# A change to a kernel

A Trainium2 kernel in Tile. Each change is traced through the code before it is run; then its result is given, and at the end why.

## The inputs

From the reference program:

~~~python
D_MODEL = 1024
BATCH = 1
SEQ = 1024
DEPTH = 1
HEAD_DIM = 64
DIFF_HEADS = 4
DIFF_WIDTH = DIFF_HEADS * 2 * HEAD_DIM
NSA_HEADS = 8
NSA_KV_HEADS = 2
NSA_GROUP = NSA_HEADS // NSA_KV_HEADS
NSA_WIDTH = NSA_HEADS * HEAD_DIM
NSA_KV_WIDTH = NSA_KV_HEADS * HEAD_DIM
CMP_BLOCK = 32
CMP_STRIDE = 16
CMP_HIDDEN = 128
SEL_BLOCK = 64
SEL_TOPN = 16
WINDOW = 512
N_GATES = 3 * NSA_HEADS
Q_BLOCK = 128
SEL_Q_BLOCK = 32
MIX_WIDTH = DIFF_WIDTH + NSA_WIDTH
D_FF = -(-8 * D_MODEL // (3 * 256)) * 256
N_ALIBI = DIFF_HEADS + NSA_HEADS
LN_EPS = 1e-5
RMS_EPS = 1e-5
NEG_INF = -1e30
DEEPNORM_ALPHA = (2.0 * DEPTH) ** 0.25
DEEPNORM_BETA = (8.0 * DEPTH) ** -0.25
OFF_DQ = 0
OFF_DK = OFF_DQ + DIFF_WIDTH
OFF_DV = OFF_DK + DIFF_WIDTH
OFF_NQ = OFF_DV + DIFF_WIDTH
OFF_CK = OFF_NQ + NSA_WIDTH
OFF_CV = OFF_CK + NSA_KV_WIDTH
OFF_SK = OFF_CV + NSA_KV_WIDTH
OFF_SV = OFF_SK + NSA_KV_WIDTH
OFF_WK = OFF_SV + NSA_KV_WIDTH
OFF_WV = OFF_WK + NSA_KV_WIDTH
N_IN = OFF_G + N_GATES
~~~

The reference program's inputs, by name, type and shape:

~~~text
x: float32 [1, 1024, 1024]
w_in: float32 [1, 1024, 2840]
diff_lq1: float32 [1, 64]
diff_lk1: float32 [1, 64]
diff_lq2: float32 [1, 64]
diff_lk2: float32 [1, 64]
diff_subln_g: float32 [1, 128]
cmp_pe_k: float32 [1, 32, 64]
cmp_w1_k: float32 [1, 2048, 128]
cmp_w2_k: float32 [1, 128, 64]
cmp_pe_v: float32 [1, 32, 64]
cmp_w1_v: float32 [1, 2048, 128]
cmp_w2_v: float32 [1, 128, 64]
w_out: float32 [1, 1024, 1024]
ln1_g: float32 [1, 1024]
ln1_b: float32 [1, 1024]
w_gate: float32 [1, 1024, 2816]
w_up: float32 [1, 1024, 2816]
w_down: float32 [1, 2816, 1024]
ln2_g: float32 [1, 1024]
ln2_b: float32 [1, 1024]
~~~

## The kernel

This version passes the check below. Parts that the changes do not touch are left out, as marked.

~~~python
import math
from contextlib import ExitStack
import numpy as np
import concourse.bass as bass
import concourse.tile as tile
from concourse import mybir
from concourse.masks import make_identity
from concourse._compat import with_exitstack
F32 = mybir.dt.float32
F32R = mybir.dt.float32r
AF = mybir.ActivationFunctionType
ALU = mybir.AluOpType
AX = mybir.AxisListType
P = 128
T = 1024
DM = 1024
NB = T // P
KT = DM // P
DFF = 2816
NF = DFF // P
NCMP = 63
NC = NCMP + 1
WIN_BLOCKS = 5
FILL_LATER = 2000
BIG = 1.0e30
ALPHA = float(np.float32(2.0 ** 0.25))
LAM_INIT = 0.8 - 0.6 * math.exp(-0.3 * 0)
SLOPES = [float(v) for v in (2.0 ** (-8.0 * (np.arange(12) + 1) / 12)).astype(np.float32)]
EPS = 1e-5
@with_exitstack
def layer_kernel(ctx: ExitStack, tc: tile.TileContext, xT, x, w_t, w_vg, w_dv, lam_in, subln,
                 pe, w1, w2, w_out, ln1, w_gate, w_up, w_down, ln2, out):
    nc = tc.nc
    const = ctx.enter_context(tc.tile_pool(name="const", bufs=1))
    big = ctx.enter_context(tc.tile_pool(name="big", bufs=8))
    slots = ctx.enter_context(tc.tile_pool(name="slots", bufs=1))
    psum = ctx.enter_context(tc.tile_pool(name="psum", bufs=1, space=bass.MemoryType.PSUM))
    dram = ctx.enter_context(tc.tile_pool(name="dram", bufs=1, space=bass.MemoryType.DRAM))
    def ps_s():
        return psum.tile([P, 512], F32, tag="S", name="psS", bufs=2)
    def ps_t():
        return psum.tile([P, 512], F32, tag="T", name="psT", bufs=3)
    def ps_o():
        return psum.tile([P, 512], F32, tag="O", name="psO", bufs=1)
    def ps_m():
        return psum.tile([P, 512], F32, tag="M", name="psM", bufs=2)
    def slot(n, dt=F32R, wide=False):
        w = 1024 + NC if n in (0, 6) else 1024
        t = slots.tile([P, w], dt, tag=f"slot{n}", name=f"slot{n}", bufs=1)
        return t if wide or w == 1024 else t[:, :1024]
    def w_tile(dt=F32R):
        return slots.tile([P, 1024], dt, tag="w", name="w", bufs=5)
    mix_d = dram.tile([NB, P, KT, P], F32, name="mix_d")
    wo_d = dram.tile([2, 4, P, 1024], F32, name="wo_d")
    x1_d = dram.tile([NB, P, DM], F32, name="x1_d")
    a_d = dram.tile([NF // 2, 7, P, 512], F32, name="a_d")
    t_d = dram.tile([NF // 2, 7, P, 512], F32, name="t_d")
    def split(src, hi, lo, l_eng="dve"):
        nc.scalar.copy(hi, src)
        eng = nc.vector if l_eng == "dve" else nc.gpsimd
        eng.tensor_sub(lo, src, hi.bitcast(F32))
    def load_split(src, hi, lo, n=1024, l_eng="dve", land=None, pieces=1):
        raw = land or w_tile(F32)
        for k in range(pieces):
            cs = slice(k * n // pieces, (k + 1) * n // pieces)
            nc.sync.dma_start(raw[:, cs], src[:, cs])
            split(raw[:, cs], hi[:, cs], lo[:, cs], l_eng)
        return hi, lo
    def load_split_here(src, hi, lo, l_eng="dve", order=(0,)):
        n = 1024 // len(order)
        for k in order:
            raw = lo[:, k * n:(k + 1) * n].bitcast(F32)
            nc.sync.dma_start(raw, src[:, k * n:(k + 1) * n])
            split(raw, hi[:, k * n:(k + 1) * n], lo[:, k * n:(k + 1) * n], l_eng)
        return hi, lo
    def w_tiles():
        lo = w_tile()
        return w_tile(), lo
    def big_tile(dt=F32R):
        return big.tile([P, 2, 1024], dt, tag="big", name="big")
    def big_tiles():
        t = big_tile()
        return [t[:, 0, :], t[:, 1, :]]
    def mm3(acc, ah, al, bh, bl, first, last, more=False):
        nc.tensor.matmul(acc, lhsT=ah, rhs=bh, start=first, stop=False, skip_group_check=more)
        nc.tensor.matmul(acc, lhsT=ah, rhs=bl, start=False, stop=False, skip_group_check=more)
        nc.tensor.matmul(acc, lhsT=al, rhs=bh, start=False, stop=last, skip_group_check=more)
    ident = const.tile([P, P], F32, name="ident")
    make_identity(nc, ident)
    mhalf = const.tile([P, 8], F32, name="mhalf")
    nc.gpsimd.memset(mhalf, -0.5)
    def rsqrt(dst, src, eng=nc.gpsimd):
        n = src.shape[-1]
        eng.tensor_scalar(dst, src, EPS, None, op0=ALU.add)
        nc.gpsimd.tensor_tensor(dst, dst, mhalf[:, :n], op=ALU.pow)
    xs = {}
    def load_x(hf, kp, pieces=1):
        xs[hf, kp] = load_split(xT[hf, kp], *big_tiles(), land=slot((0, 1, 6, 7)[kp], F32), pieces=pieces)
    def x_at(k, t0, n):
        hf, c = divmod(t0, 512)
        c += (k % 2) * 512
        return [v[:, c:c + n] for v in xs[hf, k // 2]]
    with ExitStack() as ctx_a:
        pa = ctx_a.enter_context(tc.tile_pool(name="pa", bufs=1))
        def small(shape, tag, bufs, dt=F32):
            return pa.tile(shape, dt, tag=tag, name=tag, bufs=bufs)
        def proj_rows(parts, n, i, ps, mm3=mm3):
            for wh, wl, k0, nk in parts:
                for kk in range(nk):
                    k = k0 + kk
                    mm3(ps[:, :n], *x_at(k, i * P, P), wh[:, kk * n:(kk + 1) * n], wl[:, kk * n:(kk + 1) * n],
                        k == 0, k == KT - 1)
                    yield 0.33
        def move(dst, src):
            nc.sync.dma_start(dst.bitcast(F32), src.bitcast(F32))
        def evac_k(out):
            def f(hf, ps):
                cs = slice(hf * 512, (hf + 1) * 512)
                for g in range(2):
                    own = slice(g * 64, g * 64 + 64)
                    other = slice(64 - g * 64, 128 - g * 64)
                    nc.scalar.copy(out[g][own, cs], ps[own])
                    nc.vector.tensor_sub(out[g][other, cs], ps[own], out[g][own, cs].bitcast(F32))
            return f
        def evac_q(q, scale, ps):
            nc.scalar.activation(q[0][:, 0:512], ps, AF.Copy, scale=scale)
            nc.vector.scalar_tensor_tensor(q[0][:, 512:1024], ps, scale, q[0][:, 0:512].bitcast(F32),
                                           op0=ALU.mult, op1=ALU.subtract)
            move(q[1][0:64, :], q[0][64:128, :])
            move(q[1][64:128, :], q[0][64:128, :])
            move(q[0][64:128, :], q[0][0:64, :])
        w2s = const.tile([P, 2, 64], F32, name="w2s")
        pes = const.tile([P, 2, 16], F32, name="pes")
        vcc = [const.tile([P, P], F32R, name=f"vcc{g}") for g in range(2)]
# ... lines 135 to 180 left out
        def evac_c(A):
            def f(hf, ps):
                for g in range(2):
                    src = ps[g * 64:g * 64 + 64]
                    c0 = hf * 512
                    nc.scalar.copy(A[g][0:64, c0:c0 + 512], src)
                    if hf == 0:
                        nc.vector.tensor_copy(A[g][64:128, 0:511], src[:, 1:512])
                    else:
                        nc.vector.tensor_copy(A[g][64:128, 511:1023], src)
            return f
        dsel = pa.tile([P, 1024], F32, tag="dsel", name="dsel", bufs=1)
        dwin = pa.tile([P, 640], F32, tag="dwin", name="dwin", bufs=1)
        dcmp = pa.tile([P, NC + 56], F32, tag="dcmp", name="dcmp", bufs=1)
        qscale = pa.tile([P, 12], F32, tag="qscale", name="qscale", bufs=1)
        valid = pa.tile([P, 8], F32, tag="valid", name="valid", bufs=1)
        lam = pa.tile([P, 4], F32, tag="lam", name="lam", bufs=1)
        g08 = pa.tile([P, 1], F32, tag="g08", name="g08", bufs=1)
        gates = pa.tile([P, 8, 24], F32, tag="gates", name="gates", bufs=1)
# ... lines 200 to 231 left out
        def q_of(qt, i, a):
            q = qt[1 + i // 4][a]
            c = (i % 4) * P
            return q[:, c:c + P], q[:, 512 + c:512 + c + P]
        def streamed(cols, n=1):
            return n * max(0.105, cols / 2400 + 0.0125)
        def row_ops(cols, n):
            return n * 0.24 + 0.00104 * cols
        marks, passed = [], [None]
        def proj_mm3(*args):
            n = passed[0]
            if n is None or len(marks) <= n:
                mm3(*args)
            else:
                with tc.issue_after(marks[-1 - n]):
                    mm3(*args)
        def scores(q, k, k0, width, dist, slope, m, t, cmp=None):
# ... lines 249 to 253 left out
            for h in range(n):
# ... lines 255 to 264 left out
                m1 = m if h == n - 1 else pa.tile([P, 1], F32, tag="m0", name="m0", bufs=4)
# ... lines 266 to 270 left out
        def t_tiles(width):
            if width <= 512:
                t = pa.tile([P, 1024], F32, tag="t", name="t", bufs=6)
                return [t[:, 0:512], t[:, 512:1024]]
            return [pa.tile([P, 1024], F32, tag="t", name="t", bufs=6) for _ in range(2)]
        def exps(t, width, m, r):
            nc.scalar.activation(t[:, :width], t[:, :width], AF.Exp, bias=m, scale=-1.0, accum_out=r)
        def pt_tile(dt=F32R):
            return pa.tile([P, 1024], dt, tag="pt", name="pt", bufs=3)
        def transposed_whole(srcs):
            tp = ps_t()
            for n, s in enumerate(srcs):
                nc.tensor.transpose(tp[:, n * P:(n + 1) * P], s, ident)
            w = len(srcs) * P
            pt = pt_tile(F32)
            nc.scalar.copy(pt[:, :w], tp[:, :w])
            return pt
        def transposed(srcs, rows=P):
            tp = ps_t()
            for n, s in enumerate(srcs):
                nc.tensor.transpose(tp[:rows, n * P:(n + 1) * P], s, ident)
            w = len(srcs) * P
            pt = pt_tile().rearrange("p (h n) -> p h n", h=2)
            if rows == P:
                split(tp[:, :w], pt[:, 0, :w], pt[:, 1, :w])
            else:
                nc.scalar.copy(pt[0:rows, 0, :w], tp[0:rows, :w])
                nc.vector.tensor_sub(pt[rows:2 * rows, 0, :w], tp[0:rows, :w], pt[0:rows, 0, :w].bitcast(F32))
            return pt
        def nsa_units(p, qt, K, V):
# ... lines 301 to 304 left out
            def make(i, kind):
# ... lines 306 to 309 left out
                def front():
# ... lines 311 to 314 left out
                    if kind == 0:
                        pc = pa.tile([P, 2, NC], F32, tag="pc", name="pc", bufs=3)
# ... lines 317 to 427 left out
        def proj_steps(w, hf, done):
            ps = ps_m()
            for k in range(KT):
                ks = slice(k * P, (k + 1) * P)
                proj_mm3(ps, w[0][:, ks], w[1][:, ks], *x_at(k, hf * 512, 512), k == 0, k == KT - 1)
                yield 0.65
            done(hf, ps)
        def k_fill(n, where, out, halves=(0, 1)):
            def steps():
                if 0 in halves:
                    out.extend([slot(m) for m in where])
                    out.append(load_split(w_t[n], *w_tiles(), l_eng="pool", pieces=2))
                for hf in halves:
                    yield from proj_steps(out[2], hf, evac_k(out))
                    there.add((n, hf))
            return steps, 5.2 * len(halves)
        def q_tile():
            return pa.tile([P, 1024], F32R, tag="q", name="q", bufs=4)
        def q_fill(n, hf, qt, tiles=w_tiles):
            def steps():
                if hf == 0:
                    qt.append(load_split(w_t[n], *tiles(), l_eng="pool", pieces=2))
                w = qt[0]
                def done(_, ps):
                    q = [q_tile() for _ in range(2)]
                    evac_q(q, qscale[:, n - 4:n - 3], ps)
                    qt.append(q)
                yield from proj_steps(w, hf, done)
                there.add((n, hf))
            return steps, 5.2
        dv_parts = {}
        def dv_fill(pair, where, out, blocks, tiles):
            def steps():
                if pair not in dv_parts:
                    dv_parts[pair] = [(*load_split(w_dv[pair, :, kk, :], *tiles(kk), l_eng="pool", pieces=2), 4 * kk, 4)
                                      for kk in range(2)]
                parts = dv_parts[pair]
                for i in blocks:
                    if i % 4 == 0:
                        out.append(slot(where[i // 4], F32))
                    ps = ps_m()
                    yield from proj_rows(parts, 256, i, ps, proj_mm3)
                    nc.scalar.copy(out[i // 4][:, (i % 4) * 256:(i % 4 + 1) * 256], ps[:, :256])
                    there.add(("v", pair, i))
            return steps, 2.61 * len(blocks)
        acc, wo, lnp = [None] * NB, {}, []
        def wo_copy(nh):
            def steps():
                for kp in range(KT // 2):
                    nc.sync.dma_start(wo_d[nh, kp], w_out[nh, kp])
                    yield 0.0
            return steps, 0.0
        def wo_fill(nh):
            def steps():
                for kp in range(KT // 2):
                    wo[nh, kp] = load_split_here(wo_d[nh, kp], *big_tiles(), l_eng="pool", order=(0, 1))
                yield 0.0
            return steps, 0.0
        mix_rows = {}
        def out_start(i):
            acc[i] = slot((8, 9, 10, 11, 4, 2, 3, 5)[i], F32)
            nc.sync.dma_start(acc[i], x[i * P:(i + 1) * P, :])
            mix_rows[i] = load_split_here(mix_d[i].rearrange("p k t -> p (k t)"), *w_tiles(),
                                           "dve" if i < 4 else "pool", order=(1, 0))
        def out_half(i, nh, ps):
            m = mix_rows[i]
            cs = slice(nh * 512, (nh + 1) * 512)
            for k in (4, 5, 6, 7, 0, 1, 2, 3):
                ks = slice(k * P, (k + 1) * P)
                ws = slice((k % 2) * 512, (k % 2 + 1) * 512)
                w = wo[nh, k // 2]
                mm3(ps, m[0][:, ks], m[1][:, ks], w[0][:, ws], w[1][:, ws], k == 4, k == 3)
                yield 0.65
            nc.vector.scalar_tensor_tensor(acc[i][:, cs], acc[i][:, cs], ALPHA, ps, op0=ALU.mult, op1=ALU.add)
        def norm1(i, **kw):
            layer_norm(acc[i], **kw)
            nc.sync.dma_start(x1_d[i], acc[i])
        def out_fill(i, normed):
            def steps():
                out_start(i)
                for nh in range(2):
                    yield from out_half(i, nh, ps_m())
                if normed:
                    norm1(i)
            return steps, 10.4
        def norm_params(src, after=None):
            lnp[:] = [slot(0, F32), slot(1, F32)]
            if after is not None:
                not_before(after, *lnp)
            for n in range(2):
                nc.sync.dma_start(lnp[n], src[n].unsqueeze(0).to_broadcast([P, DM]))
        def layer_norm(y, store=None, vector_only=False, st=None):
            if st is None:
                st = norm_stats(y, None, 1)
                norm_stats(y, st, 0)
            mv = const.tile([P, 4], F32, tag="mv", name="mv", bufs=2)
            nc.vector.bn_aggr(mv[:, 0:2], st)
            rsqrt(mv[:, 2:3], mv[:, 1:2], nc.vector if vector_only else nc.gpsimd)
            if vector_only:
                for hf in range(2):
                    cs = slice(hf * 512, (hf + 1) * 512)
                    nc.vector.scalar_tensor_tensor(y[:, cs], y[:, cs], mv[:, 0:1], lnp[0][:, cs],
                                                   op0=ALU.subtract, op1=ALU.mult)
                    nc.vector.scalar_tensor_tensor(y[:, cs], y[:, cs], mv[:, 2:3], lnp[1][:, cs],
                                                   op0=ALU.mult, op1=ALU.add)
                    if store is not None:
                        nc.sync.dma_start(store[:, cs], y[:, cs])
                return
            nc.vector.tensor_scalar(mv[:, 3:4], mv[:, 0:1], mv[:, 2:3], -1.0, op0=ALU.mult, op1=ALU.mult)
            nc.scalar.activation(y, y, AF.Identity, bias=mv[:, 3:4], scale=mv[:, 2:3])
            nc.gpsimd.tensor_mul(y, y, lnp[0])
            nc.vector.tensor_add(y, y, lnp[1])
            if store is not None:
                nc.sync.dma_start(store, y)
        def norm_stats(y, st, hf):
            if st is None:
                st = const.tile([P, 2, 6], F32, tag="st", name="st", bufs=4)
            nc.vector.bn_stats(st[:, hf, :], y[:, hf * 512:(hf + 1) * 512])
            return st
        def ln_fill(rows):
            def steps():
                norm_params(ln1)
                for i in rows:
                    norm1(i)
                yield 0.0
            return steps, 0.0
        def t_tile(dt=F32R):
            return pa.tile([P, 1024], dt, tag="t", name="t", bufs=6)
        warm = ps_o()
        for _ in range(8):
            nc.tensor.matmul(warm[:, :P], lhsT=ident, rhs=ident, start=True, stop=True)
        xs[0, 0], raw_x = big_tiles(), slot(0, F32)
        w3 = [w_tiles(), w_tiles(), (t_tile(), t_tile())]
        raw_w = [w_tile(F32), slot(8, F32), slot(9, F32)]
        def piece(src, raw, t, k, l_eng="dve"):
            cs = slice(k * 512, (k + 1) * 512)
            nc.sync.dma_start(raw[:, cs], src[:, cs])
            split(raw[:, cs], t[0][:, cs], t[1][:, cs], l_eng)
        piece(xT[0, 0], raw_x, xs[0, 0], 0)
        for n in range(3):
            piece(w_t[n], raw_w[n], w3[n], 0)
        piece(xT[0, 0], raw_x, xs[0, 0], 1)
        load_x(0, 1, 2)
        for n in range(3):
            piece(w_t[n], raw_w[n], w3[n], 1, "pool" if n else "dve")
        for hf in range(2):
            for kp in range(KT // 2):
                if hf or kp > 1:
                    load_x(hf, kp)
        nc.sync.dma_start(w2s, w2)
        nc.sync.dma_start(pes, pe)
        masks()
        A = [[t_tile(F32) for _ in range(2)] for _ in range(2)]
        KC, K = [slot(0, wide=True)], []
        K.append([KC[0][:, NC:], slot(1)])
        evacs = (evac_c(A[0]), evac_c(A[1]), evac_k(K[0]))
        for hf in range(2):
            ps3 = [f() for f in (ps_s, ps_m, ps_t)]
            for k in range(KT):
                ks = slice(k * P, (k + 1) * P)
                for n in range(3):
                    mm3(ps3[n], w3[n][0][:, ks], w3[n][1][:, ks], *x_at(k, hf * 512, 512), k == 0, k == KT - 1)
            for n in range(3):
                evacs[n](hf, ps3[n])
        qn = [[] for _ in range(4)]
        qd = [[] for _ in range(4)]
        kd = [[] for _ in range(4)]
        vd = [[], []]
        first_q = q_fill(4, 0, qn[0], lambda: [q_tile(), q_tile()])[0]()
        next(first_q)
        vg_parts = []
        for k0, nk in ((0, 3), (3, 3), (6, 2)):
            n = nk * 280
            hi, lo = w_tiles() if k0 == 6 else [slot(8 + 2 * (k0 // 3) + a) for a in range(2)]
            load_split(w_vg[:, k0 * 280:k0 * 280 + n], hi, lo, n)
            vg_parts.append((hi, lo, k0, nk))
        for _ in first_q:
            pass
        gelu = [compress(c, A[c]) for c in range(2)]
        KC.append(slot(6, wide=True))
        K.append([KC[1][:, NC:], slot(7)])
        V = [[slot(n) for n in sl] for sl in ((2, 3), (4, 5))]
        def vg_row(i, ps, mm3=mm3):
            yield from proj_rows(vg_parts, 280, i, ps, mm3)
            for n in range(4):
                kind, g = divmod(n, 2)
                dst = V[kind][g][:, i * P:(i + 1) * P]
                split(ps[:, n * 64:(n + 1) * 64], dst[:, 0:64], dst[:, 64:128])
            row = gates[:, i, :]
            nc.scalar.activation(row, ps[:, 256:280], AF.Exp, scale=-1.0)
            nc.vector.tensor_scalar(row, row, 1.0, None, op0=ALU.add)
            nc.vector.reciprocal(row, row)
            if i == 0:
                nc.vector.tensor_scalar(row[:, 0:24:3], row[:, 0:24:3], valid[:, 0:1], None, op0=ALU.mult)
            there.add(("vg", i))
        def vg_fill(i):
            return lambda: vg_row(i, ps_m(), proj_mm3), 3.1
        for i in range(3):
            for _ in vg_row(i, ps_t()):
                pass
        for c in range(2):
            compress_out(c, gelu[c])
        made = {}
        def nsa(p, blocks):
            if ("nsa", p) not in made:
                made["nsa", p] = nsa_units(p, qn[p], [KC[p // 2], K[p // 2][1]], [V[0][p // 2], V[1][p // 2]])
            return [(*u, {(4 + p, i // 4)} | {(3, hf) for hf in range(i // 4 + 1) if p > 1}
                     | {("vg", j) for j in range(i + 1)})
                    for i in blocks for u in made["nsa", p][2 * i:2 * i + 2]]
        def diff(h, blocks):
            if h not in made:
                made[h] = diff_units(h, qd[h], kd[h], vd[h // 2])
            return [(*made[h][i], {(8 + 2 * h, i // 4)} | {(9 + 2 * h, hf) for hf in range(i // 4 + 1)}
                     | {("v", h // 2, j) for j in range(i + 1)}) for i in blocks]
        def qf(p, hf):
            return q_fill(4 + p, hf, qn[p])
        def kf(hf):
            return k_fill(3, (), K[1], (hf,))
        def qdf(h, hf, tiles=w_tiles):
            return q_fill(8 + 2 * h, hf, qd[h], tiles)
        def kdf(h, hf):
            return k_fill(9 + 2 * h, ((0, 1), (2, 4))[h % 2], kd[h], (hf,))
        def dvf(pair, blocks):
            tiles = [lambda kk: w_tiles(), lambda kk: [slot(n) for n in ((10, 11), (3, 5))[kk]]][pair]
            return dv_fill(pair, ((8, 9), (6, 7))[pair], vd[pair], blocks, tiles)
        held = []
        def finish_held():
            while held:
                held.pop(0)()
        def held_fill():
            def steps():
                tc.cur_priority -= FILL_LATER
                held.extend(late)
                late.clear()
                finish_held()
                tc.cur_priority += FILL_LATER
                yield 0.0
            return steps, 0.0, {("row", h, 0) for h in range(4)}
        phases = [
            ([(nsa, 0, (2, 1, 0, 3, 4, 5, 6, 7))],
             [vg_fill(3), vg_fill(4), qf(0, 1), vg_fill(5), vg_fill(6), vg_fill(7), qf(1, 0), kf(0), kf(1)],
             2, 1, 80, 8),
            ([(nsa, 1, range(8))],
             [qf(1, 1), wo_copy(0), dvf(0, range(8)), qf(2, 0)], 2, 1, 80, 8),
            ([(nsa, 2, range(7))],
             [qf(2, 1), kdf(0, 0), wo_copy(1), qf(3, 0), kdf(0, 1)], 2, 1, 60, 8),
            ([(nsa, 2, (7,)), (nsa, 3, (1, 0, 2, 3, 5, 4, 6, 7))],
             [qf(3, 1), qdf(0, 0), kdf(1, 0), kdf(1, 1)], 2, 1, 60, 8),
            ([(diff, 0, (2, 1, 0, 3, 5, 4, 6, 7))],
             [qdf(0, 1), qdf(1, 0), dvf(1, range(4))], 1, 1.25, 200, None),
            ([(diff, 1, range(8))],
             [qdf(1, 1), kdf(2, 0), qdf(2, 0), kdf(2, 1)], 1, 1.4, 60, None),
            ([(diff, 2, range(4))],
             [kdf(3, 0), kdf(3, 1), qdf(3, 0)], 2, 1.25, 130, None),
            ([(diff, 3, range(4))],
             [qdf(2, 1), dvf(1, range(4, 8))], 2, 1.25, 60, None),
            ([(diff, 2, (4, 7, 6, 5))],
             [wo_fill(0), qdf(3, 1), wo_fill(1), held_fill(), out_fill(0, False), out_fill(1, False)], 2, 1.25, 40, None),
            ([(diff, 3, range(4, 8))],
             [ln_fill((0, 1)), out_fill(2, True), out_fill(3, True)], 2, 0.9, 60, None),
        ]
        pending = []
        def finish_unit(pump, later):
            held.extend(late)
            late.clear()
            if pending:
                back, work = pending.pop(0)
                tc.cur_priority += later
                back(lambda part: pump and pump(part, work))
                tc.cur_priority -= later
            finish_held()
        for parts, fillers, look, ahead, later, passed[0] in phases:
            units = [u for make, head, blocks in parts for u in make(head, blocks)]
            beside = [p[1] for p in pending] + [u[2] for u in units][:-look]
            given = sum(f[1] for f in fillers)
            even = (given + sum(pe for pe, _ in beside)) / sum(dve for _, dve in beside)
            share = lambda w: max(0.2, even * w[1] - w[0])
            rate = given / sum(map(share, beside)) * ahead
            queue = [(f[0], f[2] if len(f) > 2 else set()) for f in fillers]
            run = {"gen": None, "spent": 0.0, "due": 0.0}
            def step():
                if run["gen"] is None:
                    if not queue or not queue[0][1] <= there:
                        return False
                    run["gen"] = queue.pop(0)[0]()
                tc.cur_priority += FILL_LATER
                c = next(run["gen"], None)
                tc.cur_priority -= FILL_LATER
                if c is None:
                    run["gen"] = None
                else:
                    run["spent"] += c
                return True
            def pump(part, work):
                while run["spent"] < run["due"] + part * share(work) * rate and step():
                    pass
                if part > 0.999:
                    run["due"] += share(work) * rate
            for front, back, work, needs in units:
                while not needs <= there:
                    assert step()
                    while run["gen"]:
                        step()
                front()
                pending.append((back, work))
                while len(pending) > look:
                    finish_unit(pump, later)
            while step():
                pass
        while pending or late:
            finish_unit(None, 60)
    pb = ctx.enter_context(tc.tile_pool(name="pb", bufs=1, reuse_waits="tile"))
    LO, HI = slice(0, 512), slice(512, 1024)
    def x_tile(name):
        return [pb.tile([P, 4, 512], F32R, tag=name, name=name)]
    def x_big():
        return [big_tile().rearrange("p a (b n) -> p (a b) n", n=512)]
    def x_slots(n):
        return [w_tile().rearrange("p (k n) -> p k n", n=512) for _ in range(n)]
    X = {n: (x_tile(f"x{n}h"), x_tile(f"x{n}l")) for n in ("11", "21")}
    def x_put(name, i, rows):
        tp = ps_t()
        for k in range(4):
            nc.tensor.transpose(tp[:, k * P:(k + 1) * P], rows[:, k * P:(k + 1) * P], ident)
        src = tp.rearrange("p (k t) -> p k t", t=P)
        h, l = X[name]
        n = 4 // len(h)
        cs = slice((i % 4) * P, (i % 4 + 1) * P)
        for j in range(len(h)):
            split(src[:, j * n:(j + 1) * n], h[j][:, :, cs], l[j][:, :, cs])
    def half_tile(n):
        return pb.tile([P, 512], F32, tag=f"half{n}", name=f"half{n}")
    def x_sums(i):
        b11, b21 = acc[i - 4][:, LO], acc[i - 4][:, HI]
        b12, b22 = acc[i][:, LO], acc[i][:, HI]
        t3, t2 = half_tile(2 * (i % 2)), half_tile(2 * (i % 2) + 1)
        nc.vector.tensor_sub(b11, b12, b11)
        nc.vector.tensor_sub(t3, b22, b12)
        x_put("T3", i, t3)
        nc.vector.tensor_sub(t2, b22, b11)
        x_put("T2", i, t2)
        nc.gpsimd.tensor_sub(b21, b21, t2)
    def out_half_now(i, nh, ps):
        for _ in out_half(i, nh, ps):
            pass
    for i in (4, 5):
        out_start(i)
    for i in range(4):
        x_put("11", i, acc[i][:, LO])
        x_put("21", i, acc[i][:, HI])
        if i == 2:
            for nh in range(2):
                out_half_now(4, nh, ps_s())
            norm1(4)
    for n in ("T3", "T2"):
        X[n] = (x_tile(f"x{n}h"), x_tile(f"x{n}l"))
    for nh in range(2):
        out_half_now(5, nh, ps_m())
    x_sums(4)
    norm1(5)
    for i in (6, 7):
        out_start(i)
    for nh in range(2):
        out_half_now(6, nh, ps_s())
    x_sums(5)
    norm1(6)
    for nh in range(2):
        out_half_now(7, nh, ps_m())
    x_sums(6)
    norm1(7, vector_only=True)
    turns = {"banks": 0, "gate": 0}
    def banks():
        turns["banks"] += 1
        return [ps_s(), ps_s(), ps_m(), ps_m()] if turns["banks"] % 2 else [ps_o(), ps_t(), ps_t(), ps_t()]
    def product(bank, op, name, more=False):
        for k in range(4):
            n = 4 // len(X[name][0])
            bh, bl = (t[k // n][:, k % n, :] for t in X[name])
            ks = slice(k * P, (k + 1) * P)
            mm3(bank, op[0][:, ks], op[1][:, ks], bh, bl, not more and k == 0, k == 3, more)
    def one_op(n, src):
        t = slot(n)
        split(src, t[:, LO], t[:, HI])
        return t[:, LO], t[:, HI]
    def two_ops(raw):
        t = big_tiles()
        split(raw, *t)
        return [[v[:, part] for v in t] for part in (LO, HI)]
    def gate_up(u, w, f, sa):
        raw1, raw2 = slot((6, 7)[u % 2], F32), slot(0, F32) if u % 2 else w_tile(F32)
        nc.sync.dma_start(raw1, w[f])
        nc.sync.dma_start(raw2, w[f + 1])
        a11, a12, a21, a22 = raw1[:, LO], raw1[:, HI], raw2[:, LO], raw2[:, HI]
        c11, c12, c21, u_ = banks()
        places = (5, 10, 9) if u == 1 else (4, 2, 3)
        o11, o12 = two_ops(raw1)
        product(c11, o11, "11")
        nc.scalar.copy(sa, c11)
        product(c11, o12, "21", True)
        yield c11
        sb, sc = half_tile(2), half_tile(3)
        nc.vector.tensor_sub(a21, a11, a21)
        o3 = one_op(places[0], a21)
        yield
        nc.vector.tensor_sub(a21, a22, a21)
        nc.vector.tensor_add(a11, a21, a11)
        nc.vector.tensor_sub(a12, a12, a21)
        o1, o4 = two_ops(raw1)
        o2 = one_op(places[1], a21)
        o22 = one_op(places[2], a22)
        product(c21, o3, "T3")
        nc.scalar.copy(sb, c21)
        product(c12, o1, "T1")
        nc.scalar.copy(sc, c12)
        nc.gpsimd.tensor_add(sb, sb, sc)
        product(c12, o4, "22", True)
        product(u_, o2, "T2")
        nc.vector.tensor_add(sa, u_, sa)
        nc.gpsimd.tensor_add(sb, sb, sa)
        nc.vector.tensor_add(sc, c12, sa)
        product(c21, o22, "T4", True)
        nc.vector.tensor_add(sa, c21, sa)
        yield (c11, sc), (sa, sb)
    def gate_tile():
        turns["gate"] += 1
        return slot((1, 8, 5)[(turns["gate"] - 1) % 3], F32)
    def down_weights(p):
        f1, f2 = slot(11, F32), slot(9, F32)
        nc.sync.dma_start(f1, w_down[2 * p])
        nc.sync.dma_start(f2, w_down[2 * p + 1])
        for n, t in ((0, f1[:, LO]), (1, f2[:, LO]), (2, f2[:, HI])):
            nc.sync.dma_start(t_d[p, n], t)
        nc.vector.tensor_sub(f1[:, HI], f2[:, HI], f1[:, HI])
        nc.vector.tensor_add(f1[:, LO], f1[:, HI], f1[:, LO])
        nc.vector.tensor_sub(f2[:, HI], f2[:, HI], f1[:, LO])
        nc.vector.tensor_sub(f2[:, LO], f2[:, LO], f1[:, LO])
        for n, t in ((1, f2[:, HI]), (2, f1[:, LO]), (3, f1[:, HI]), (4, f2[:, LO])):
            nc.sync.dma_start(t_d[p, 2 + n], t)
    def hidden_operands(p, g):
        a11, a21, a12, a22 = g[0][:, LO], g[0][:, HI], g[1][:, LO], g[1][:, HI]
        q0, q1 = slot(10, F32), slot(11, F32)
        nc.sync.dma_start(a_d[p, 0], a11)
        nc.sync.dma_start(a_d[p, 1], a12)
        nc.sync.dma_start(a_d[p, 2], a22)
        nc.vector.tensor_sub(a21, a11, a21)
        nc.vector.tensor_sub(q0[:, LO], a22, a21)
        nc.vector.tensor_add(q0[:, HI], q0[:, LO], a11)
        nc.vector.tensor_sub(q1[:, LO], a12, q0[:, LO])
        for n, t in ((3, a21), (2, q0[:, LO]), (1, q0[:, HI]), (4, q1[:, LO])):
            nc.sync.dma_start(a_d[p, 2 + n], t)
# ... lines 878 to 912 left out
    A_AT = {1: 0, 2: 1, 4: 2, 5: 3, 6: 4, 7: 5, 3: 6}
    B_AT = {1: 0, 2: 1, 3: 2, 5: 3, 6: 4, 7: 5, 4: 6}
    n_step = [0]
    X_TAGS = ["x11h", "x11l", "x21h", "x21l", "xT3h", "xT3l", "xT2h", "xT2l"]
    PLACES = X_TAGS[:6] + ["big"] * 4 + X_TAGS[6:] + ["big"] * 4
    def place():
        n_step[0] += 1
        return PLACES[(n_step[0] - 1) % len(PLACES)]
    def down_operand(n, p, where):
        op = big_tile() if where == "big" else pb.tile([P, 2, 1024], F32R, tag=where, name="op")
        raw = op[:, 1, :].bitcast(F32)
        nc.sync.dma_start(raw[:, LO], a_d[p, A_AT[n]])
        nc.sync.dma_start(raw[:, HI], t_d[p, B_AT[n]])
        split(raw, op[:, 0, :], op[:, 1, :])
        return op
    def mm_down(bank, op, j, first, last, more):
        js = slice(j * P, (j + 1) * P)
        mm3(bank, op[:, 0, js], op[:, 1, js], op[:, 0, HI], op[:, 1, HI], first, last, more)
    NP = NF // 2
    def down(n, bs, more=False):
        for p in range(NP):
            op = down_operand(n, p, place())
            for j in range(4):
                mm_down(bs[j], op, j, not more and p == 0, p == NP - 1, more)
    def halves(*n):
        return [t[:, part] for t in [slot(k, F32) for k in n] for part in (LO, HI)]
    def not_before(src, *tiles):
        for t in tiles:
            nc.vector.tensor_copy(t[:, 0:1], src[:, 0:1])
    def residual(i, t, after):
        acc[i] = t
        not_before(after, t)
        nc.sync.dma_start(t, x1_d[i])
    def add_to(i, part, src):
        dst = acc[i][:, part]
        nc.vector.scalar_tensor_tensor(dst, dst, ALPHA, src, op0=ALU.mult, op1=ALU.add)
# ... lines 949 to 980 left out
    for j in range(4):
# ... lines 982 to 985 left out
        s = const.tile([P, 3, 6], F32, tag="st3", name="st3", bufs=4)[:, :3 if j == 3 else 2, :]
# ... lines 987 to 1001 left out
def _cols(w, start, n):
    return w[:, start:start + n].reshape(KT, P, n).transpose(1, 0, 2)
def _layout(inputs):
# ... lines 1005 to 1007 left out
    OFF_DQ, OFF_DK, OFF_DV, OFF_NQ = 0, 512, 1024, 1536
    OFF_CK, OFF_CV, OFF_SK, OFF_SV, OFF_WK, OFF_WV, OFF_G = 2048, 2176, 2304, 2432, 2560, 2688, 2816
# ... lines 1010 to 1022 left out
    tiles = lambda m: m.reshape(KT, P, NF, P).transpose(2, 1, 0, 3).reshape(NF, P, KT * P)
# ... lines 1024 to 1041 left out
def kernel(**inputs):
# ... lines 1043 to 1046 left out
    for name, a in _layout(inputs).items():
        a = np.ascontiguousarray(a)
        arrays[f"in_{name}_dram"] = a
        args.append(nc.dram_tensor(f"in_{name}_dram", a.shape, mybir.dt.from_np(a.dtype), kind="ExternalInput").ap())
    args.append(nc.dram_tensor("out_0_dram", (T, DM), F32, kind="ExternalOutput").ap())
# ... lines 1052 to 1056 left out
~~~

## The check

Each version is built for the chip and then run in the instruction-level simulator with its race detector on. The run must end, and the outputs must be finite and agree with the reference within bounds. A version can fail by a data race, a semaphore race, a deadlock, NaN or inf, wrong values, a read of memory that it has not written, or a refusal by the build. The simulator fills memory that was never written with NaN and refuses most reads of bytes that still belong to an earlier tile. Tile gives a tile its slot at its first write; tiles of one tag take their slots in the order in which the code first writes them, while other ready work may be reordered; a deadlock over slots is found when the kernel is built.

## Change 1, to the kernel above

~~~diff
--- before.py
+++ after.py
@@ -665,16 +665,15 @@
             return steps, 0.0, {("row", h, 0) for h in range(4)}
         phases = [
             ([(nsa, 0, (2, 1, 0, 3, 4, 5, 6, 7))],
-             [vg_fill(3), vg_fill(4), qf(0, 1), vg_fill(5), vg_fill(6), vg_fill(7), qf(1, 0), kf(0), kf(1)],
-             2, 1, 80, 8),
+             [vg_fill(3), vg_fill(4), qf(0, 1), vg_fill(5), vg_fill(6), vg_fill(7), qf(1, 0)], 2, 1, 80, 8),
             ([(nsa, 1, range(8))],
-             [qf(1, 1), wo_copy(0), dvf(0, range(8)), qf(2, 0)], 2, 1, 80, 8),
+             [qf(1, 1), kf(0), qf(2, 0), wo_copy(0), dvf(0, range(4))], 2, 1, 80, 8),
             ([(nsa, 2, range(7))],
-             [qf(2, 1), kdf(0, 0), wo_copy(1), qf(3, 0), kdf(0, 1)], 2, 1, 60, 8),
+             [dvf(0, range(4, 8)), kf(1), qf(2, 1), wo_copy(1), kdf(0, 0), qf(3, 0)], 2, 1, 60, 8),
             ([(nsa, 2, (7,)), (nsa, 3, (1, 0, 2, 3, 5, 4, 6, 7))],
-             [qf(3, 1), qdf(0, 0), kdf(1, 0), kdf(1, 1)], 2, 1, 60, 8),
+             [kdf(0, 1), qf(3, 1), qdf(0, 0), kdf(1, 0)], 2, 1, 60, 8),
             ([(diff, 0, (2, 1, 0, 3, 5, 4, 6, 7))],
-             [qdf(0, 1), qdf(1, 0), dvf(1, range(4))], 1, 1.25, 200, None),
+             [kdf(1, 1), qdf(0, 1), qdf(1, 0), dvf(1, range(4))], 1, 1.25, 200, None),
             ([(diff, 1, range(8))],
              [qdf(1, 1), kdf(2, 0), qdf(2, 0), kdf(2, 1)], 1, 1.4, 60, None),
             ([(diff, 2, range(4))],
~~~

### Trace

1. The diff, hunk by hunk (one hunk, five filler lists).
 - Phase 0 (nsa 0): loses `kf(0), kf(1)`.
 - Phase 1 (nsa 1): `qf(1,1), kf(0), qf(2,0), wo_copy(0), dvf(0, range(4))`. Touches tag "w" (5 slots), tag "q" (4), tag "M" (2 banks), slots 6 to 9.
 - Phase 2 (nsa 2): `dvf(0, 4..7), kf(1), qf(2,1), wo_copy(1), kdf(0,0), qf(3,0)`. Touches "w", "q", "M", slots 9, 6, 7, 0, 1.
 - Phase 3: `kdf(0,1)` moves in front; `kdf(1,1)` leaves.
 - Phase 4 (diff 0): `kdf(1,1)` moves in front.

2. Order of execution of the fills. `step` takes `queue.pop(0)` and finishes one generator before the next, and each phase ends with `while step(): pass`. The traced order of fills is therefore exactly the list order, whatever the pacing in `pump` is.

3. Does every unit still find its inputs? nsa 2 needs `(3, hf) for hf in range(i // 4 + 1) if p > 1`. Blocks 0 to 3 need (3,0), made in phase 1. Blocks 4 to 6 need (3,1) and (6,1), both in the phase 2 queue, which `while not needs <= there: assert step()` drains. diff 0 needs (8,0), (9,0) and ("v",0,j), all made by the end of phase 3; (9,1) is made in phase 3 and (8,1) comes from the phase 4 queue. diff 1 needs (11,1), made in phase 4. No assert fires.

4. Slots of the moved fills. `kf` has `where` = (), so it allocates none; it writes K[1], that is the tiles of slots 6 and 7. `kdf(0,0)` takes slots 0 and 1 later in phase 2 than before, and `kdf(1,0)` still takes 2 and 4 in phase 3. `dvf(0)` takes 8 and 9, last read by `vg_parts` in phase 0, which keeps all its vg fills. Nothing conflicts here.

5. Tag "q": does `qf(2,0)` come too early? It needs two of four slots while q1's halves hold four. q1 half 0 is used by nsa 1 blocks 0 to 3. The phase gives 5.2*3 + 2.61*4 = 26.04, and `qf(2,0)` ends at 15.6, about 60 % of the phase. The exact point depends on work weights inside nsa_units, which is left out; this stays open and is not relied on.

6. Tag "w", `bufs=5`. Each `load_split(..., *w_tiles(), ...)` first-writes raw, hi, lo: three tiles. raw is free after both pieces; hi and lo live until the last matmul that reads them.
 In the old order:
 - `qf(1,0)` holds 2; `kf(0)` adds 3, making 5; `kf(1)` frees k; `qf(1,1)` frees q1.
 - `dvf(0)` loads kk=0 (3, then 2 held), then kk=1 (2+3 = 5), and all eight blocks run before `qf(2,0)`.
 The peak is exactly 5.

7. The same count in the new order.
 - After `qf(1,1)`: 0 held.
 - `kf(0)`: `out.append(load_split(w_t[n], *w_tiles(), ...))`, 3 tiles, 2 held after raw. `kf(1)` reads `out[2]`, so hi and lo stay held.
 - `qf(2,0)`: `qt.append(load_split(w_t[n], *tiles(), ...))` with the default `w_tiles`, 2+3 = 5, 4 held after raw. `qf(2,1)` reads `qt[0]`, so they stay held.
 - `wo_copy(0)`: DRAM to DRAM, none.
 - `dvf(0, range(4))`: pair 0 uses `lambda kk: w_tiles()`. For kk=0 raw takes the fifth slot. The first write of hi, `nc.scalar.copy(hi, src)`, needs a sixth. raw cannot leave, because that copy and the subtraction into lo read it.

8. Can a held slot be released first? k's hi and lo are released after the matmuls of `kf(1)`, and q2's after those of `qf(2,1)`. Both are traced after `dvf(0, 4..7)`. May they be reordered ahead, being otherwise ready? Their output is a `ps_m()` tile of tag "M", and tiles of one tag get first writes in code order. Eight "M" tiles of `dvf(0)` come before. The first of them is written by `mm3` in `proj_rows` reading `wh` = the hi that has no slot. So hi of dv waits for `kf(1)` or `qf(2,1)`, they wait for dv's first "M" tile, and that waits for hi of dv. The cycle closes.

9. Does some other rule break it? The priority shifts (`tc.cur_priority += FILL_LATER`) change the choice among ready work, not slot order. Even with hi and lo placed, kk=1 would want three more. Uses of "w" in left-out lines could only add holders.

10. Remaining places, briefly. Phase 2 end would hold kd0 and q3 (4); phase 3 frees both by `kdf(0,1)` and `qf(3,1)` before `qdf(0,0)` and `kdf(1,0)` load, peak 5; phase 4 frees both before `qdf(1,0)` loads. These fit. `dvf(1)` places hi and lo in slots 10, 11, 3, 5 and only raw in "w".

11. Weighing. The only certain fault is the slot cycle of steps 7 and 8, on every schedule: four held plus three wanted against five. Tile finds slot deadlocks when the kernel is built, so it is met before any value is computed. The forecast is a deadlock at the `dvf(0, range(4))` load in phase 1.

Verdict before the run: it deadlocks (chance of passing: 3 in 100).

### Result

The version deadlocked.

~~~text
DeadlockException: Deadlock detected!
Tile big_6941 (needed by I-6942, InstDMACopy from kernel.py::73) is waiting for a slot of tag 'big' (without tag= or offset=, a tile's tag is its name) of pool 'big' (bufs=8); all of that tag's slots are held by big_105, big_131, big_148, big_153, big_158, big_163, big_168, big_173.
Tile w_2447 (needed by I-2450, InstTensorCopy from kernel.py::59) is waiting for a slot of tag 'w' (without tag= or offset=, a tile's tag is its name) of pool 'slots' (bufs=5); all of that tag's slots are held by w_1980, w_1981, w_2184, w_2185, w_2448.
If the tiles on a line above must be live at the same time, raise bufs= for their tag or give some of them another tag.
  line 1051, in kernel: with tile.TileContext(nc, schedule_with_timeline_sim=True) as tc:
~~~

## Trying a fix

Steps 7 and 8 found it: w_2447 is dv's hi, w_2448 its raw, w_1980/w_1981 and w_2184/w_2185 the held pairs of `kf` and `qf(2, 0)`; big_6941 waits behind them. `dvf(0)` needs all five slots, so it must finish before `kf(0)` loads.

~~~diff
--- before.py
+++ after.py
@@ -668,7 +668,7 @@
              [vg_fill(3), vg_fill(4), qf(0, 1), vg_fill(5), vg_fill(6), vg_fill(7), qf(1, 0)], 2, 1, 80, 8),
             ([(nsa, 1, range(8))],
-             [qf(1, 1), kf(0), qf(2, 0), wo_copy(0), dvf(0, range(4))], 2, 1, 80, 8),
+             [qf(1, 1), wo_copy(0), dvf(0, range(8)), kf(0), qf(2, 0)], 2, 1, 80, 8),
             ([(nsa, 2, range(7))],
-             [dvf(0, range(4, 8)), kf(1), qf(2, 1), wo_copy(1), kdf(0, 0), qf(3, 0)], 2, 1, 60, 8),
+             [kf(1), qf(2, 1), wo_copy(1), kdf(0, 0), qf(3, 0)], 2, 1, 60, 8),
             ([(nsa, 2, (7,)), (nsa, 3, (1, 0, 2, 3, 5, 4, 6, 7))],
              [kdf(0, 1), qf(3, 1), qdf(0, 0), kdf(1, 0)], 2, 1, 60, 8),
~~~

After `qf(1, 1)` tag "w" is empty, so `dvf(0)` peaks at five and leaves nothing held. `kf(0)` then holds two and `qf(2, 0)` peaks at five; `kf(1)` and `qf(2, 1)` free both pairs before `kdf(0, 0)`. Later loads also peak at five. `qf(2, 0)` is again last in its phase, which eases tag "q". The remaining risk is a wait in left-out unit code or a fault hidden by the deadlock. Chance of passing: 87 in 100.

The patched version passed the check.

The pass agrees with the forecast counts for tag "w"; the patched version was not run on a chip. The patch cures the fault. It gives up the split of `dvf(0)` over two phases and keeps the later, divided `kf`. "it must finish before `kf(0)` loads" is too strong: by the printed counts, `dvf(0)` could also load once `kf(1)` and `qf(2, 1)` have freed their pairs.

## Why change 1 failed

The rule that decides is a stated property of Tile: tiles of one tag are first written in code order, so a fill that would free slots cannot overtake one whose "M" tiles come earlier. The counts come from `load_split` and `w_tiles`. Before the change, both `kf` halves and `qf(1, 1)` ran ahead of an undivided `dvf(0)`, and `qf(2, 0)` loaded after it.

On a chip. The build stops while the instructions are being ordered, so no program exists and nothing reaches a chip.

The trace in hindsight. Steps 7 and 8 decided it, and the listed holders match their count.

One slip, outside the argument, is in step 1: phase 1 "slots 6 to 9". `where[i // 4]` for blocks 0 to 3 gives slot 8 only, so phase 1 touches 6, 7 and 8; slot 9 comes with blocks 4 to 7.

Step 5 left tag "q" open because it leans on work weights inside `nsa_units`. The message names no "q" tile. The patched version puts `qf(2, 0)` last in phase 1 again, so its pass does not settle whether the earlier place was safe.

Step 9 allowed for unseen users of "w"; the k, q2 and dv loads alone account for the holders.

To carry over. When fills that share a weight tile are split or moved apart in a list like this, count the tag's live tiles at every load, each from its first write to its last read, raw tile included. Then check whether the fill that frees them must wait for the loading fill through the order of first writes of any tag that both use, as here the PSUM tag "M".
